# A change to a kernel

A Trainium2 kernel in raw Bass. Each change is traced through the code before it is run; then its result is given, and at the end why.

## The inputs

From the reference program:

~~~python
D_MODEL = 2048
BATCH = 1
SEQ = 256
DEPTH = 2
DEC_BATCH = 8
DEC_SEQ = 1
PAST_LEN = 2048
PAGE_SIZE = 128
N_EVEN = (DEPTH + 1) // 2
N_ODD = DEPTH // 2
EPS = 1e-6
NEG_INF = -1e30
A_HEADS = 16
A_KV_HEADS = 4
A_GROUP = A_HEADS // A_KV_HEADS
HEAD_DIM = 64
A_WIDTH = A_HEADS * HEAD_DIM
A_KV_WIDTH = A_KV_HEADS * HEAD_DIM
WINDOW = 128
SWA_BLOCK = 128
ROPE_THETA = 10000.0
CONV_DIM = D_MODEL // 2
CONV_W = 3
GLA_HEADS = 4
GLA_WIDTH = D_MODEL // 2
GLA_DV = GLA_WIDTH // GLA_HEADS
GLA_DK = GLA_DV // 2
GLA_K_WIDTH = GLA_HEADS * GLA_DK
GLA_RANK = 16
GLA_TAU = 16.0
GLA_CHUNK = 64
POOL_DIM = D_MODEL // 2
POOL_WINDOWS = (2, 4, 8, 16)
POOL_GROUPS = 4
POOL_GDIM = POOL_DIM // POOL_GROUPS
POOL_BUF = 15
D_FF = -(-8 * D_MODEL // (3 * 256)) * 256
EVEN_IN = A_WIDTH + 2 * A_KV_WIDTH + 3 * CONV_DIM
EVEN_OUT = A_WIDTH + CONV_DIM
ODD_IN = 2 * GLA_K_WIDTH + 2 * GLA_WIDTH + GLA_RANK + POOL_DIM
ODD_OUT = GLA_WIDTH + POOL_DIM
~~~

The reference program's inputs, by name, type and shape:

~~~text
x_prompt: float32 [1, 256, 2048]
x_sample: float32 [8, 1, 2048]
cache_swa_k: float32 [1, 8, 128, 4, 64]
cache_swa_v: float32 [1, 8, 128, 4, 64]
state_conv: float32 [1, 8, 2, 1024]
state_gla: float32 [1, 8, 4, 128, 256]
state_pool: float32 [1, 8, 15, 1024]
norm_mix: float32 [2, 2048]
norm_ffn: float32 [2, 2048]
w_in_even: float32 [1, 2048, 4608]
w_out_even: float32 [1, 2048, 2048]
q_norm: float32 [1, 64]
k_norm: float32 [1, 64]
attn_sinks: float32 [1, 16]
conv_w: float32 [1, 3, 1024]
w_in_odd: float32 [1, 2048, 4112]
w_out_odd: float32 [1, 2048, 2048]
w_alpha_up: float32 [1, 16, 512]
b_alpha: float32 [1, 512]
gla_out_norm: float32 [1, 256]
w_pool: float32 [1, 4, 256, 256]
pool_scale: float32 [1, 1024]
w_gate: float32 [2, 2048, 5632]
w_up: float32 [2, 2048, 5632]
w_down: float32 [2, 5632, 2048]
~~~

## The kernel

This version passes the check below. Parts that the changes do not touch are left out, as marked.

~~~python
from contextlib import ExitStack
import numpy as np
import concourse.bass as bass
from concourse import mybir
F32 = mybir.dt.float32
F32R = mybir.dt.float32r
BF16 = mybir.dt.bfloat16
I32 = mybir.dt.int32
ALU = mybir.AluOpType
ACT = mybir.ActivationFunctionType
AX = mybir.AxisListType.X
P = 128
D = 2048
TP, NB = 256, 8
T = TP + NB
KC = D // P
FF = 5632
FC = FF // P
HD, NH, NKV, GRP = 64, 16, 4, 4
PAST = 2048
EPS = 1e-6
GH, GDK, GDV = 4, 128, 256
# ... lines 23 to 27 left out
RING = 4
AHEAD = 3
IN_UNITS = KC // 2
EVEN_GROUPS = 9
ATT = 31
U_EVEN = 0
U_OUT_E = U_EVEN + EVEN_GROUPS * IN_UNITS
U_FFN0 = U_OUT_E + 4 * IN_UNITS
GU_ITERS = FF // COLS
DN_UNITS = FC // 2
U_DN0 = U_FFN0 + GU_ITERS * 2 * IN_UNITS
U_ODD = U_DN0 + 4 * DN_UNITS
U_OUT_O = U_ODD + 8 * IN_UNITS + 2
# ... lines 41 to 43 left out
G_EVEN = 0
G_OUT_E = G_EVEN + EVEN_GROUPS
G_FFN0 = G_OUT_E + 4
G_DN0 = G_FFN0 + 2 * GU_ITERS
G_ODD = G_DN0 + 4
G_OUT_O = G_ODD + 9
G_FFN1 = G_OUT_O + 4
G_DN1 = G_FFN1 + 2 * GU_ITERS
V_MIX, V_FFN, V_CONV, V_PSC, V_BAL, V_GLA, V_Q, V_K = 0, 32, 64, 88, 96, 100, 102, 103
# ... lines 53 to 68 left out
    half = HD // 2
# ... lines 70 to 92 left out
def decoder_step(nc, a, o):
# ... lines 94 to 97 left out
    with ctx:
# ... lines 99 to 101 left out
        def put(name, shape, at, dt=F32):
            size = 1
            for s in shape[1:]:
                size *= s
            size *= 2 if dt == BF16 else 4
            used[name] = (at, at + size)
            return nc.alloc_sbuf_tensor_at(name, shape, dt, offset=at)
        def after(name):
            return (used[name][1] + 31) // 32 * 32
# ... lines 111 to 116 left out
        hh = put("hh", [P, FC, T], after("wlo"), F32R)
        hl = put("hl", [P, FC, T], after("hh"), F32R)
        sqs = put("sqs", [P, 2, 4, T], after("hl"))
        acc4, sq4 = sqs[:, 0, :, :], sqs[:, 1, :, :]
        gbuf = put("gbuf", [P, 4, T], after("sqs"))
        ubuf = put("ubuf", [P, 4, T], after("gbuf"))
        rstd = put("rstd", [P, T], after("ubuf"))
        seed = put("seed", [P, T], after("rstd"))
        ones = put("ones", [P, P], after("seed"))
        cst = put("cst", [P, C_ALL], after("ones"))
        vec = put("vec", [P, NVEC], after("cst"))
        maskb = put("maskb", [P, 2 * P], after("vec"), BF16)
# ... lines 129 to 135 stand in the diff
        rot = cst[:, C_ROT:C_ROT + P]
        ya, yb = used["hh"][0], used["hl"][0]
        reg_a, end_a = ya + KC * T * 4, used["hh"][1]
        reg_b, end_b = yb + KC * T * 4, used["hl"][1]
# ... lines 140 to 161 left out
        yh, yl = hh, hl
        vtok = put("vtok", [P, 2, 1024], ya)
        oF = put("oF", [P, 8, T], yb)
# ... lines 165 to 173 left out
        zr = put("zr", [16, T], after("attS"))
# ... lines 175 to 187 left out
        ps = ctx.enter_context(nc.psum_tensor("ps", [P, 8, 512], F32))
        psf = ps[:, :, :].rearrange("p b n -> p (b n)")
        raw_full = [sem(f"raw_full{s}") for s in range(RING)]
        raw_up = [sem(f"raw_up{s}") for s in range(RING)]
        hi_done = sem("hi_done")
        lo_done = sem("lo_done")
        units_done = sem("units_done")
        tile_done = sem("tile_done")
        evac_t = sem("evac_t")
        evac_g = sem("evac_g")
# ... lines 198 to 201 left out
        sq_done = sem("sq_done")
        acc_sum = sem("acc_sum")
        acc_done = sem("acc_done")
        ss_done = sem("ss_done")
        std_done = sem("std_done")
# ... lines 207 to 210 left out
        hid_done = sem("hid_done")
# ... lines 212 to 219 left out
        ms_done = sem("ms_done")
# ... lines 221 to 286 left out
        sg_silu = sem("sg_silu")
        oc_ok = sem("oc_ok")
        och = sem("och")
# ... lines 290 to 304 left out
        small_ok = sem("small_ok")
        evac_y = sem("evac_y")
        d_y = [sem("d_y0"), sem("d_y1")]
        def at_turn(eng, i, step, first):
            if i is None:
                return first
            return i * step + first if isinstance(i, int) else eng.snap(i * step + first)
# ... lines 312 to 319 left out
        def split_hi(act, n, i=None, step=0, up=None):
# ... lines 321 to 326 left out
            act.wait_ge(raw_full[n % RING], landed)
            if up is not None:
                act.wait_ge(raw_up[n % RING], up)
            if n >= RING:
                act.wait_ge(units_done, free)
# ... lines 332 to 334 left out
        def split_lo(dve, n, i=None, step=0):
            if beyond(n, i, step):
                return
            dve.wait_ge(hi_done, at_turn(dve, i, step, n + 1))
            for dst, src, hi in zip(pieces(wlo, n, True), pieces(raw, n), pieces(whi, n, True)):
                ins = dve.tensor_tensor(dst, src, hi.bitcast(F32), ALU.subtract)
            ins.then_inc(lo_done, 1)
        block = ctx.enter_context(nc.Block())
        @block.sync
        def _(sp):
# ... lines 345 to 389 left out
            for base in ODD_COLS:
                if base is None:
                    for j in range(2):
                        sp.wait_ge(lo_done, n - RING + 1)
                        sp.dma_start(raw[:, n % RING, :].rearrange("p (k n) -> p k n", k=8),
                                     w_odd[8 * P * j:8 * P * (j + 1), ZR:ZR + P].rearrange("(k p) n -> p k n", p=P)
                                     ).then_inc(raw_full[n % RING], 16)
# ... lines 397 to 414 left out
        def _(pe):
            def unit(n, yhi, ylo, k0, bank, first, last, i=None, step=0, taken=None, single=False):
                pe.wait_ge(lo_done, at_turn(pe, i, step, n + 1))
                s = n % RING
                for t in range(4):
                    if taken is not None and t < 3:
                        pe.wait_ge(evac_t, taken[0] + t)
                    if taken is not None and t == 3:
                        pe.wait_ge(evac_g, taken[1])
                    for kk in range(2):
                        c = kk * COLS + t * P
                        for m, (w, r) in enumerate(((whi, yhi), (whi, ylo), (wlo, yhi))):
                            mm = pe.matmul(ps[:, bank + t, 0:T], w[:, s, c:c + P], r[:, k0 + kk, :],
                                           start=first and kk == 0 and m == 0, stop=last and kk == 1 and m == 2)
                    if single and last and t < 3:
                        mm.then_inc(tile_done, 1)
                mm.then_inc(units_done, 1)
            def norm_sum(m):
                if m == 0:
                    pe.wait_ge(acc_done, 3)
                    chunks = 4
                else:
                    pe.wait_ge(acc_sum, m)
# ... lines 438 to 457 left out
            def kv_T():
                pe.wait_ge(qk_ready, 3)
                pe.wait_ge(evac_g, G_EVEN + 3)
# ... lines 461 to 528 left out
            for u in range(EVEN_GROUPS * IN_UNITS):
# ... lines 530 to 534 left out
                unit(U_EVEN + u, xh, xl, 2 * j, 0, j == 0, j == IN_UNITS - 1, single=True,
                     taken=(3 * g - 2, G_EVEN + g) if g and j == 0 else None)
# ... lines 537 to 545 left out
                i, at = divmod(u - ATT, 4)
# ... lines 547 to 560 left out
            def out_proj(U, G, order, tiles, even):
                with pe.Fori(0, 2, 1) as i:
                    for h in range(2):
                        for j in range(IN_UNITS):
                            if j == 0:
                                pe.wait_ge(evac_g, at_turn(pe, i, 2, G - 1) if h == 0 else at_turn(pe, i, 2, G))
                            if h == 1 and j == 0 and not even:
                                pe.wait_ge(ostd, 1)
                            if even and h == 0 and j in (0, 2):
                                pe.wait_ge(conv_l, 1 + j // 2)
                            if even and h == 0 and j == 3:
                                pe.wait_ge(o_done, 9)
                            if not even and h == 0 and j in (0, 2):
                                pe.wait_ge(pml, 4 + 2 * j)
                            if not even and h == 0 and j in (4, 6):
                                pe.wait_ge(ocl, j // 2 - 1)
                            taken = None
                            if h == 0 and j == 0:
                                taken = (tiles - 2, at_turn(pe, i, 1, G))
                            unit(U + IN_UNITS * h + j, yh, yl, 2 * order[j], 4 * h, j == 0, j == IN_UNITS - 1,
                                 i=i, step=2 * IN_UNITS, taken=taken)
            def ffn(layer, U, G, m):
                def gate_up(i, peeled):
                    for h in range(2):
                        for j in range(IN_UNITS):
                            if j == 0:
                                pe.wait_ge(evac_g, at_turn(pe, i, 2, G - 1 + h))
                            if peeled and h == 0:
                                pe.wait_ge(xl_done, 4 * m + j // 2 + 1)
                            if peeled and h == 1 and j == 0:
                                pe.wait_ge(rstd_done, m + 1)
                            unit(U + IN_UNITS * h + j, xh, xl, 2 * j, 4 * h, j == 0, j == IN_UNITS - 1,
                                 i=i, step=2 * IN_UNITS)
                            if peeled and h == 0 and j == 5:
                                pe.wait_ge(evac_g, G)
                                norm_sum(m)
                gate_up(None, True)
                with pe.Fori(1, GU_ITERS, 1) as i:
# ... lines 599 to 615 stand in the diff
                pe.wait_ge(evac_g, G_ODD + 2)
                pe.wait_ge(d_odd, 16)
                for h in range(GH):
                    mm = pe.matmul(ps[:, 4 + h, 0:T], wup[:, h * P:(h + 1) * P], zr[:, :], start=True, stop=True)
# ... lines 620 to 638 left out
            def v_T(half):
                pe.wait_ge(evac_g, G_ODD + 4 + half)
# ... lines 641 to 660 left out
            def gla_out(h):
# ... lines 662 to 667 left out
                for e in range(2):
                    for n in range(NCH):
                        r, q = CH * (n % 2), n // 2
                        out = ps[:, 4 if n % 2 == 0 else 7, e * P + q * CH:e * P + (q + 1) * CH]
                        c0 = h * GDV + e * P
# ... lines 673 to 713 left out
            def out_sum():
# ... lines 715 to 717 left out
                for h in range(GH):
                    for e in range(2):
                        q = 2 * (h % 2) + e
                        mm = pe.matmul(ps[:, 4 + h, 0:T], ones[:, :], (sq4 if h < 2 else acc4)[:, q, :], start=e == 0, stop=e == 1)
                mm.then_inc(oss, 1)
            tiles_before = 3 * EVEN_GROUPS
            for q, (col, s0) in enumerate(zip(ODD_COLS, ODD_FIRST)):
                G = G_ODD + q
                units = IN_UNITS if col is not None else 2
                for j in range(units):
                    s = s0 + j
# ... lines 729 to 739 stand in the diff
                        if q == 0:
# ... lines 741 to 750 stand in the diff
                    if s == 10:
                        pe.wait_ge(std_done, 3)
                        gate_rank()
                    if s == 20:
# ... lines 755 to 780 left out
        def _(act):
            steps = [0]
            def own(ins):
                steps[0] += 1
                ins.then_inc(ac, 1)
                act.wait_ge(ac, steps[0])
# ... lines 787 to 789 left out
            def norm_prep(m, g, G, base, i=None):
                taken = at_turn(act, i, 2, G + 1)
                added = 3 * m + max(g - 1, 0) if i is None else at_turn(act, i, 1 + g, 3 * m)
                c0 = 4 * g
                if m:
                    act.wait_ge(evac_g, taken)
                else:
                    act.wait_ge(d_x[g], 16)
                if i is not None or g > 1:
                    act.wait_ge(acc_done, added)
                c = c0 if i is None else act.snap(i * 8 + c0)
                for t in range(2 if m == g == 0 else 0, 4):
                    ins = act.activation(xh[:, c0 + t, :] if i is None else xh[:, bass.ds(c + t, 1), :],
                                         x[:, c0 + t, :] if i is None else x[:, bass.ds(c + t, 1), :], ACT.Copy,
                                         scale=vec[:, base + c0 + t:base + c0 + t + 1] if i is None
                                         else vec[:, bass.ds(c + base + t, 1)])
                ins.then_inc(xh_done, 1)
                slot = slice(min(g, 1), min(g, 1) + 1) if i is None or g else bass.ds(i, 1)
                act.activation(sqs[:, slot, :, :].rearrange("p o c t -> p (o c t)"),
                               (x[:, c0:c0 + 4, :] if i is None else x[:, bass.ds(c, 4), :]).rearrange("p c t -> p (c t)"),
                               ACT.Square).then_inc(sq_done, 1)
            def inverse_root(r, v, sums, count):
                own(act.activation(r, sums, ACT.Ln, scale=1.0 / count, bias=eps[:, :]))
                act.activation(r, r, ACT.Exp, scale=-0.5)
                return act.activation(v, sums, ACT.Identity, scale=1.0 / count, bias=eps[:, :])
# ... lines 815 to 820 stand in the diff
                ins = act.activation(xh[:, t, :], x[:, t, :], ACT.Copy, scale=vec[:, V_MIX + t:V_MIX + t + 1])
            ins.then_inc(xh_first, 1)
            split_hi(act, 0)
            norm_prep(0, 0, 0, V_MIX)
            split_hi(act, 1)
            split_hi(act, 2)
            norm_prep(0, 1, 1, V_MIX)
# ... lines 828 to 831 left out
            def exps(i):
# ... lines 833 to 841 left out
                act.activation(small[:, b + 16:b + 20], small[:, b + 8:b + 12], ACT.Exp).then_inc(exp_done, 1)
            def take_pT(i):
# ... lines 844 to 847 left out
                act.activation(pT[:, 0:nkb, :], ps[:, 6:6 + nkb, :], ACT.Copy).then_inc(pT_ok, 1)
            def out_hi(i):
                q, kv, p, r, nk = item(i)
                act.wait_ge(pv_done, i + 1)
                act.activation(yh[r:r + HD, 4 * p:4 * p + 4, q * P:(q + 1) * P],
                               ps[r:r + HD, 6, :].rearrange("p (g t) -> p g t", g=4), ACT.Copy).then_inc(oh_done, 1)
# ... lines 854 to 856 left out
            for u in range(EVEN_GROUPS * IN_UNITS):
# ... lines 858 to 863 left out
                if u == 5:
                    act.wait_ge(ms_done, 2)
                    root(0)
                if u == 14:
                    act.wait_ge(d_cst, 16)
                    act.activation(maskb[:, :], cst[:, C_MASK:C_MASK + 2 * P], ACT.Copy).then_inc(maskb_ok, 1)
                    act.activation(identb[:, :], ident, ACT.Copy).then_inc(maskb_ok, 1)
# ... lines 871 to 876 left out
                if u in (10, 11, 12, 13):
                    r, p = divmod(u - 10, 2)
                    src = a["attn_sinks"][0, 8 * p + 4 * r:8 * p + 4 * r + 4].unsqueeze(1).unsqueeze(2)
                    at = HD * r + 32 * p
                    act.dma_start(sink_col[at:at + 32, :], src.broadcast_to([4, NB, 1])).then_inc(d_sink, 16)
# ... lines 882 to 885 left out
                for q, (c0, nq) in enumerate(((0, 4), (4, 4), (8, 2))):
                    if u == IN_UNITS * q + 7:
                        act.wait_ge(evac_g, G_EVEN + q + 1)
                        if q:
                            act.wait_ge(qnorm, q)
                        act.activation(sq4[:, 0:nq, :], qk[:, c0:c0 + nq, :], ACT.Square).then_inc(qsq, 1)
                    if u == IN_UNITS * q + 9:
                        act.wait_ge(qss, q + 1)
                        inverse_root(ubuf[:, 0:nq, :], sq4[:, 0:nq, :], ps[:, 4:4 + nq, 0:T], HD).then_inc(qstd, 1)
                if u == 30:
                    act.wait_ge(kv_ps, 1)
                    act.activation(vT[:, :, :].rearrange("p q c -> p (q c)"), ps[:, 4, :], ACT.Copy).then_inc(kv_tok, 1)
                if u == 33:
                    act.wait_ge(qk_ready, 3)
                    act.wait_ge(evac_g, G_EVEN + 3)
                    act.dma_start(o_kv[:, 0, :, :], qk[:, 8:10, P:T]).then_inc(d_out, 16)
                    act.dma_start(o_kv[:, 1, :, :], vF[:, :, P:T]).then_inc(d_out, 16)
                for h in range(2):
                    if u == (48, 71)[h]:
                        act.wait_ge(conv_y, h + 1)
                        act.activation(yh[:, 8 + 4 * h:12 + 4 * h, :], gbuf[:, :, :], ACT.Copy).then_inc(conv_h, 1)
                i, at = divmod(u - ATT, 4)
# ... lines 908 to 915 left out
                if u == 64:
                    act.wait_ge(sS_done, 1)
                    act.activation(sT[:, :], ps[:, 4, 0:P], ACT.Copy).then_inc(sT_ok, 1)
                if u == 65:
# ... lines 920 to 922 left out
                    act.activation(small[:, 52:53], small[:, 50:51], ACT.Exp).then_inc(eS_done, 1)
                if u == 67:
                    act.wait_ge(pTS_ps, 1)
                    act.activation(pTS[:, :], ps[:, 6, 0:192], ACT.Copy).then_inc(pTS_ok, 1)
                if u == 69:
                    act.wait_ge(oS_ok, 1)
                    act.activation(yh[:, 0:8, TP:T], prod[:, :].rearrange("p (c b) -> p c b", c=8), ACT.Copy).then_inc(oh_done, 1)
                if u == 70:
                    conv_rows(1)
            def out_proj(U, G, m, base, split_rows):
                with act.Fori(0, 2, 1) as i:
                    for h in range(2):
                        for j in range(IN_UNITS):
                            n = U + IN_UNITS * h + j + AHEAD
                            up = (16 * (h + 1), 32) if split_rows and (j + AHEAD) in ATTN_UNITS else None
                            split_hi(act, n, i=i, step=2 * IN_UNITS, up=up)
                        norm_prep(m, h, G + h, base, i=i)
            def ffn(layer, U, G, m):
                def gate_up(i, peeled):
                    for k in range(2 * IN_UNITS):
# ... lines 943 to 945 left out
                        if k == IN_UNITS - 1:
                            act.wait_ge(evac_g, at_turn(act, i, 2, G + 1))
                            act.activation(gbuf[:, :, :], gbuf[:, :, :], ACT.Silu).then_inc(silu_done, 1)
                    act.wait_ge(h_ready, at_turn(act, i, 1, 11 * layer + 1))
                    dst = hh[:, 0:4, :] if i is None else hh[:, bass.ds(act.snap(i * 4), 4), :]
                    act.activation(dst, ubuf[:, :, :], ACT.Copy).then_inc(hh_done, 1)
# ... lines 952 to 954 left out
                U2, G2 = U + 2 * IN_UNITS * GU_ITERS, G + 2 * GU_ITERS
# ... lines 956 to 962 left out
                for k in range(4 * DN_UNITS):
                    split_hi(act, U2 + k + AHEAD)
                    q, at = divmod(k, DN_UNITS)
                    if q and at == 2:
                        act.wait_ge(evac_g, G2 + q)
# ... lines 968 to 973 left out
            act.wait_ge(evac_g, G_ODD)
            act.wait_ge(units_done, U_ODD)
# ... lines 976 to 994 left out
            def pool_rows(half):
                hs = slice(4 * half, 4 * half + 4)
                act.wait_ge(evac_g, G_ODD + 6 + half)
                act.dma_start(o_pp[:, hs, :], ext[:, :, TP:TP + PB]).then_inc(d_pt[0], 16)
                act.dma_start(o_ps[:, hs, :], pst[:, hs, :]).then_inc(d_pt[1], 16)
            for s in range(U_OUT_O - U_ODD):
# ... lines 1001 to 1006 left out
                if s == 12:
                    own(act.activation(sq4[:, :, :], sq4[:, :, :], ACT.Exp, scale=-1.0))
                    act.activation(sq4[:, :, :], sq4[:, :, :], ACT.Ln, bias=ones[:, 0:1]).then_inc(ln_ok, 1)
                if s == 15:
                    act.wait_ge(b_ok, 1)
                    act.activation(acc4[:, :, :], gbuf[:, :, :], ACT.Exp, scale=1.0 / 16)
                    act.activation(sq4[:, :, :], gbuf[:, :, :], ACT.Exp, scale=-1.0 / 16).then_inc(eb_ok, 1)
# ... lines 1014 to 1053 left out
                for half in range(2):
                    if s == 42 + 8 * half:
                        pool_rows(half)
                    if 44 + 8 * half <= s < 48 + 8 * half:
                        c = 4 * half + s - 44 - 8 * half
# ... lines 1059 to 1070 stand in the diff
                if s == 57:
# ... lines 1072 to 1077 stand in the diff
            out_proj(U_OUT_O, G_OUT_O, 3, V_FFN + KC, False)
            act.wait_ge(d_go[0], 32)
            act.wait_ge(d_go[1], 32)
            act.wait_ge(d_gso[0], 64)
            act.wait_ge(d_gso[1], 64)
# ... lines 1083 to 1098 left out
        def _(dve):
            steps = [0]
            def own(ins):
                steps[0] += 1
                ins.then_inc(dv, 1)
                dve.wait_ge(dv, steps[0])
            def norm_rest(r, c0, base, i=None):
                dve.wait_ge(xh_done, at_turn(dve, i, 2, r + 1))
                if r == 0:
                    dve.wait_ge(d_x[0], 16)
                c = c0 if i is None else dve.snap(i * 8 + c0)
                for t in range(2 if r == 0 else 0, 4):
                    at = slice(c0 + t, c0 + t + 1) if i is None else bass.ds(c + t, 1)
# ... lines 1112 to 1117 stand in the diff
                return dve.scalar_tensor_tensor(out, scratch, 1.5, r, ALU.add, ALU.mult)
            def norm_factor(m):
                dve.wait_ge(std_done, m + 1)
                refine(seed[:, :], acc4[:, 0, :], acc4[:, 1, :], rstd[:, :]).then_inc(rstd_done, 1)
                dve.wait_ge(rstd_done, m + 1)
            def take(G, dst, scale, tiles=4, done=None):
                for t in range(tiles):
                    if t == 3:
                        dve.wait_ge(units_done, done)
                    else:
                        dve.wait_ge(tile_done, take.tiles + t + 1)
                    ins = dve.tensor_tensor(dst(t), ps[:, t, 0:T], scale, ALU.mult)
                    ins.then_inc(evac_g if t == tiles - 1 else evac_t, 1)
# ... lines 1131 to 1134 left out
            for t in range(2):
                ins = dve.scalar_tensor_tensor(xl[:, t, :], x[:, t, :], vec[:, V_MIX + t:V_MIX + t + 1], xh[:, t, :].bitcast(F32),
# ... lines 1137 to 1146 left out
            def row_max(i):
# ... lines 1148 to 1153 left out
                dve.tensor_tensor(small[:, b + 8:b + 12], small[:, b + 4:b + 8], sink_row[:, 4 * kv:4 * kv + 4],
                                  ALU.add).then_inc(negm_done, 1)
            def normalise(i):
# ... lines 1157 to 1161 left out
                dve.tensor_tensor(prob[:, i % 2, :, 0:nk], prob[:, i % 2, :, 0:nk],
                                  small[:, b + 20:b + 24].unsqueeze(2).broadcast_to([P, GRP, nk]), ALU.mult).then_inc(pn_done, 1)
            def out_lo(i):
                q, kv, p, r, nk = item(i)
                dve.wait_ge(oh_done, i + 1)
                at = (slice(r, r + HD), slice(4 * p, 4 * p + 4), slice(q * P, (q + 1) * P))
                dve.tensor_tensor(yl[at], ps[r:r + HD, 6, :].rearrange("p (g t) -> p g t", g=4), yh[at].bitcast(F32),
                                  ALU.subtract).then_inc(o_done, 1)
            def conv(h, j):
                for t in range(4):
                    w = vec[:, V_CONV + 8 * j + 4 * h + t:V_CONV + 8 * j + 4 * h + t + 1]
                    for dst, src in ((gbuf[:, t, 0:TP], conv_in[:, t, j:j + TP]),
                                     (gbuf[:, t, TP:T], conv_in[:, t, 258 + NB * j:266 + NB * j])):
                        if j == 0:
                            ins = dve.tensor_scalar(dst, src, w, None, ALU.mult)
                        else:
                            ins = dve.scalar_tensor_tensor(dst, src, w, dst, ALU.mult, ALU.add)
                own(ins)
            for u in range(EVEN_GROUPS * IN_UNITS):
                done = U_EVEN + u + 1
# ... lines 1182 to 1187 stand in the diff
                    norm_rest(2, 8, V_MIX)
                if u == 2:
                    norm_rest(3, 12, V_MIX)
                if u == 16:
# ... lines 1192 to 1199 left out
                if j == IN_UNITS - 1:
                    if g < 3:
                        take(G_EVEN + g, lambda t: qk[:, 4 * g + t, :] if 4 * g + t < 10 else vF[:, t - 2, :], rstd[:, :], done=done)
                    else:
# ... lines 1204 to 1206 left out
                        elif part == 1:
                            take(G_EVEN + g, lambda t: ubuf[:, t, :], rstd[:, :], done=done)
                            dve.wait_ge(evac_g, G_EVEN + g + 1)
# ... lines 1210 to 1216 left out
                        else:
                            take(G_EVEN + g, lambda t: ubuf[:, t, :], rstd[:, :], done=done)
                if j == IN_UNITS - 1:
                    split_lo(dve, U_EVEN + u + AHEAD)
                for h in range(2):
                    if u == (48, 71)[h]:
                        dve.wait_ge(evac_g, G_EVEN + 6 + 3 * h)
                        dve.tensor_tensor(gbuf[:, :, :], ubuf[:, :, :], gbuf[:, :, :], ALU.mult).then_inc(conv_y, 1)
                    if u == (50, 71)[h]:
# ... lines 1226 to 1234 stand in the diff
                    if u == IN_UNITS * q + 10:
                        dve.wait_ge(qstd, q + 1)
                        own(refine(ubuf[:, 0:n, :], sq4[:, 0:n, :], gbuf[:, 0:n, :], ubuf[:, 0:n, :]))
                        dve.scalar_tensor_tensor(qk[:, cs, :], qk[:, cs, :], gain, ubuf[:, 0:n, :], ALU.mult, ALU.mult).then_inc(qnorm, 1)
                    if u == IN_UNITS * q + 13:
# ... lines 1240 to 1242 left out
                        dve.tensor_tensor(gbuf[:, 0:n, :], ps[:, 4:4 + n, 0:T], sin, ALU.mult)
                        own(dve.tensor_tensor(qk[:, cs, :], qk[:, cs, :], cos, ALU.mult))
                        dve.tensor_tensor(qk[:, cs, :], qk[:, cs, :], gbuf[:, 0:n, :], ALU.add).then_inc(qk_ready, 1)
                        dve.wait_ge(qk_ready, q + 1)
                i, at = divmod(u - ATT, 4)
# ... lines 1248 to 1259 left out
                if u == 63:
                    for p in range(2):
                        k = qk[:, 8 + p, TP:T].unsqueeze(1).broadcast_to([P, 4, NB])
                        ins = dve.tensor_tensor(prod[:, 32 * p:32 * p + 32].rearrange("p (c b) -> p c b", c=4),
                                                qk[:, 4 * p:4 * p + 4, TP:T], k, ALU.mult)
                    ins.then_inc(prod_ok, 1)
                if u == 65:
                    dve.wait_ge(sR_done, 1)
                    own(dve.reduce_max(small[:, 48:49], ps[:, 5, 0:P + 1], AX))
                    own(dve.scalar_tensor_tensor(small[:, 49:50], small[:, 48:49], -HD ** -0.5, nsink_col[:, :], ALU.mult, ALU.min))
                    dve.tensor_tensor(small[:, 50:51], small[:, 49:50], sink_col[:, :], ALU.add).then_inc(nS_done, 1)
                if u == 66:
                    dve.wait_ge(eS_done, 1)
                    own(dve.tensor_tensor(small[:, 51:52], small[:, 51:52], small[:, 52:53], ALU.add))
# ... lines 1274 to 1279 stand in the diff
                    for p in range(2):
                        v = vF[:, p, TP:T].unsqueeze(1).broadcast_to([P, 4, NB])
                        ins = dve.tensor_tensor(prod[:, 32 * p:32 * p + 32].rearrange("p (c b) -> p c b", c=4),
                                                pTS[:, P + 32 * p:P + 32 * p + 32].rearrange("p (c b) -> p c b", c=4), v, ALU.mult)
                    own(ins)
                    for r in range(2):
# ... lines 1286 to 1288 left out
                        ins = dve.tensor_tensor(sums, mine, sums, ALU.add)
                    ins.then_inc(oS_ok, 1)
                if u == 69:
                    dve.wait_ge(oh_done, 9)
# ... lines 1293 to 1318 stand in the diff
                            dve.wait_ge(units_done, at_turn(dve, i, 2 * IN_UNITS, U + IN_UNITS))
                            dve.tensor_tensor(gbuf[:, :, :], ps[:, 0:4, 0:T], scale, ALU.mult).then_inc(evac_g, 1)
                    dve.wait_ge(units_done, at_turn(dve, i, 2 * IN_UNITS, U + 2 * IN_UNITS))
                    dve.tensor_tensor(ubuf[:, :, :], ps[:, 4:8, 0:T], scale, ALU.mult).then_inc(evac_g, 1)
                    evac_g_then = at_turn(dve, i, 2, G + 2)
                    silu_done_then = at_turn(dve, i, 1, it + 1)
                    dve.wait_ge(evac_g, evac_g_then)
                    dve.wait_ge(silu_done, silu_done_then)
                    dve.tensor_tensor(ubuf[:, :, :], ubuf[:, :, :], gbuf[:, :, :], ALU.mult).then_inc(h_ready, 1)
                    at = slice(0, 4) if i is None else bass.ds(dve.snap(i * 4), 4)
                    dve.wait_ge(hh_done, at_turn(dve, i, 1, it + 1))
                    dve.tensor_tensor(hl[:, at, :], ubuf[:, :, :], hh[:, at, :].bitcast(F32), ALU.subtract).then_inc(hid_done, 1)
                gate_up(None, True)
# ... lines 1332 to 1345 stand in the diff
                        split_lo(dve, U2 + DN_UNITS * q + j + AHEAD)
                    h = q % 2
                    stage = (gbuf, ubuf)[h]
                    if q > 1:
                        dve.wait_ge(d_y[h], 16)
                    if q < 3:
                        dve.wait_ge(units_done, U2 + DN_UNITS * (q + 1))
                        dve.tensor_tensor(stage[:, :, :], ps[:, 4 * h:4 * h + 4, 0:T], x[:, 4 * q:4 * q + 4, :],
                                          ALU.add).then_inc(evac_g, 1)
# ... lines 1355 to 1365 stand in the diff
            def gla_states(h):
                dve.wait_ge(dl_ps, h + 1)
                if h >= 2:
                    dve.wait_ge(go_ps, h - 1)
                    dve.wait_ge(d_go[h % 2], 16)
                own(dve.tensor_copy(st[:, h % 2, 0, :], ps[:, 5, 0:GDV]))
                for n in range(1, NCH):
                    ins = dve.scalar_tensor_tensor(st[:, h % 2, n, :], st[:, h % 2, n - 1, :],
                                                   acc4[:, h, CH * n + CH - 1:CH * n + CH],
# ... lines 1375 to 1378 left out
            def dec_state(q):
# ... lines 1380 to 1382 left out
                for k in range(2):
                    h = 2 * hp + k
                    ins = dve.scalar_tensor_tensor(sgl[:, q % 4, k, :], sgl[:, q % 4, k, :], acc4[:, h, TP + b:TP + b + 1],
                                                   ps[:, 5 + q % 2, k * GDV:(k + 1) * GDV], ALU.mult, ALU.add)
                ins.then_inc(sg_ok, 1)
            def window_means(g):
# ... lines 1389 to 1399 left out
                own(dve.reduce_sum(small[:, 0:16].rearrange("p (c b) -> p c b", c=2),
                                   pst[:, 2 * g:2 * g + 2, :].rearrange("p c (b j) -> p c b j", b=NB)[:, :, :, 16 - w:16], AX))
                dve.tensor_tensor(dmix[:, :, 0:16], dmix[:, :, 0:16], u[:, :, 0:16], ALU.subtract)
                dve.scalar_tensor_tensor(dmix[:, :, TP:T], small[:, 0:16].rearrange("p (c b) -> p c b", c=2), 1.0 / w, new,
                                         ALU.mult, ALU.subtract).then_inc(dmix_ok, 1)
            for s in range(U_OUT_O - U_ODD):
                done = U_ODD + s + 1
# ... lines 1407 to 1419 stand in the diff
                    if q == 4:
                        dve.wait_ge(vt_ps, 1)
                    take(G_ODD + q, lambda t: vf[:, t, :], rstd[:, :], done=done)
                if q in (5, 6):
# ... lines 1424 to 1427 left out
                    for t in range(4):
                        if t == 3:
                            dve.wait_ge(units_done, done)
                        else:
                            dve.wait_ge(tile_done, take.tiles + t + 1)
                        dve.tensor_tensor(ext[:, t, PB:PB + TP], ps[:, t, 0:TP], rstd[:, 0:TP], ALU.mult)
                        dve.tensor_tensor(pst[:, 4 * (q - 5) + t, PB::16], ps[:, t, TP:T], rstd[:, TP:T], ALU.mult
                                          ).then_inc(evac_g if t == 3 else evac_t, 1)
# ... lines 1436 to 1452 left out
                if s == 14:
                    dve.wait_ge(d0_ok, 3)
                    flat = [z[:, :, :].rearrange("p h t -> p (h t)") for z in (gbuf, d0, acc4)]
                    dve.tensor_tensor_scan(flat[0], flat[1], flat[2], 0.0, ALU.mult, ALU.add).then_inc(b_ok, 1)
                if s == 17:
                    scale = GDK ** -0.5
                    dve.wait_ge(eb_ok, 1)
                    dve.wait_ge(evac_g, G_ODD + 3)
# ... lines 1461 to 1463 left out
                    dve.tensor_tensor(sq4[:, :, :], kg[:, :, :], sq4[:, :, :], ALU.mult).then_inc(kd_ok, 1)
# ... lines 1465 to 1498 left out
                for half in range(2):
                    if s == 42 + 8 * half:
                        window_means(2 * half)
                    if 44 + 8 * half <= s < 48 + 8 * half:
                        c = 4 * half + s - 44 - 8 * half
                        dve.wait_ge(pmh, c + 1)
                        dve.scalar_tensor_tensor(yl[:, 8 + c, :], ps[:, 4, 0:T], vec[:, V_PSC + c:V_PSC + c + 1],
                                                 yh[:, 8 + c, :].bitcast(F32), ALU.mult, ALU.subtract).then_inc(pml, 1)
                    if s == 45 + 8 * half:
                        window_means(2 * half + 1)
                    if s == 60 + 2 * half:
                        for t in range(4):
                            c = 4 * half + t
                            ins = dve.scalar_tensor_tensor(oF[:, c, :], oF[:, c, :], vec[:, V_GLA + c % 2:V_GLA + c % 2 + 1],
                                                           vf[:, c // 2, :], ALU.mult, ALU.mult)
                        own(ins)
                    hs = slice(4 * half, 4 * half + 4)
# ... lines 1516 to 1526 stand in the diff
            steps = [0]
            def own(ins):
# ... lines 1529 to 1552 stand in the diff
            pool.wait_ge(ms_done, 2)
            pool.memset(d0[:, :, 0:TP:CH], 0.0).then_inc(d0_ok, 2)
            pool.memset(d0[:, :, TP:T], 0.0).then_inc(d0_ok, 1)
            def window_sums(g):
                w, cp = WIN[g], 2 * (g % 2)
                pool.wait_ge(evac_g, G_ODD + 6 + g // 2)
# ... lines 1559 to 1564 left out
                while k < w:
                    n -= k
                    dst = tree[:, lvl, :, 0:n]
                    ins = pool.tensor_tensor(dst, src[:, :, 0:n], src[:, :, k:k + n], ALU.add)
                    k *= 2
                    if k < w:
                        own(ins)
                    src, lvl = dst, 1 - lvl
# ... lines 1573 to 1579 stand in the diff
        "w_gate", "w_up", "w_down"]
_SENT = ["cache_swa_k", "cache_swa_v", "state_gla", "w_in_even", "w_out_even", "attn_sinks", "w_in_odd", "w_out_odd",
         "w_alpha_up", "w_pool", "w_gate", "w_up", "w_down"]
_OUTS = [(P, KC, T), (P, 2, 2, T - P), (NB, P - 1, NKV, HD), (NB, P - 1, NKV, HD), (P, 8, 26), (1, 1, GH, GDK, GDV),
# ... lines 1584 to 1589 left out
def kernel(**inputs):
# ... lines 1591 to 1605 left out
    y, kv, k_old, v_old, conv, gp, gs, pp, pst = (r.results[0][f"out_{i}"] for i in range(len(_OUTS)))
# ... lines 1607 to 1610 left out
    conv = unchunked(conv)
# ... lines 1612 to 1614 left out
~~~

## The check

Each version is built for the chip and then run in the instruction-level simulator with its race detector on. The run must end, and the outputs must be finite and agree with the reference within bounds. A version can fail by a data race, a semaphore race, a deadlock, NaN or inf, wrong values, a read of memory that it has not written, or a refusal by the build. The simulator fills memory that was never written with NaN and refuses most reads of bytes that still belong to an earlier tile.

## Change 1, to the kernel above

~~~diff
--- before.py
+++ after.py
@@ -129,7 +129,8 @@
         identb = put("identb", [P, P], after("maskb"), BF16)
         eps = put("eps", [P, 1], after("identb"))
         small = put("small", [P, 64], after("eps"))
-        spare = after("small")
+        small_a = put("small_a", [P, 1], after("small"))
+        spare = after("small_a")
         assert spare <= 229344
         ident = cst[:, C_ID:C_ID + P]
         blk = cst[:, C_BLK:C_BLK + P]
@@ -599,17 +600,16 @@
                     gate_up(i, False)
                 U2, G2 = U + 2 * IN_UNITS * GU_ITERS, G + 2 * GU_ITERS
                 hid = GU_ITERS * (layer + 1)
-                with pe.Fori(0, 2, 1) as i:
-                    for h in range(2):
-                        for j in range(DN_UNITS):
-                            if j == 0:
-                                pe.wait_ge(evac_g, at_turn(pe, i, 2, G2 - 1 + h))
-                            if h == 0 and j == 0:
-                                pe.wait_ge(hid_done, hid - 1)
-                            if h == 0 and j == 20:
-                                pe.wait_ge(hid_done, hid)
-                            unit(U2 + DN_UNITS * h + j, hh, hl, 2 * j, 4 * h, j == 0, j == DN_UNITS - 1,
-                                 i=i, step=2 * DN_UNITS, single=layer == 1 and h == 1)
+                for q in range(4):
+                    for j in range(DN_UNITS):
+                        if j == 0:
+                            pe.wait_ge(evac_g, G2 - 1 + q)
+                        if q == 0 and j == 0:
+                            pe.wait_ge(hid_done, hid - 1)
+                        if q == 0 and j == 20:
+                            pe.wait_ge(hid_done, hid)
+                        unit(U2 + DN_UNITS * q + j, hh, hl, 2 * j, 4 * (q % 2), j == 0, j == DN_UNITS - 1,
+                             single=layer == 1 and q == 3)
             out_proj(U_OUT_E, G_OUT_E, OUT_E_ORDER, 3 * EVEN_GROUPS, True)
             ffn(0, U_FFN0, G_FFN0, 1)
             def gate_rank():
@@ -729,11 +729,9 @@
                     n = U_ODD + s
                     if col is None:
                         pe.wait_ge(lo_done, n + 1)
-                        if j == 0:
-                            pe.wait_ge(evac_t, tiles_before - 2)
                         for k in range(8):
                             for m, (w, r) in enumerate(((whi, xh), (whi, xl), (wlo, xh))):
-                                mm = pe.matmul(ps[0:80, 0, 0:T], w[:, n % RING, k * P:k * P + 80], r[:, 8 * j + k, :],
+                                mm = pe.matmul(ps[0:80, 7, 0:T], w[:, n % RING, k * P:k * P + 80], r[:, 8 * j + k, :],
                                                start=j == k == m == 0, stop=j == 1 and k == 7 and m == 2)
                         mm.then_inc(units_done, 1)
                     else:
@@ -741,10 +739,8 @@
                             pe.wait_ge(xl_done, 8 + j // 2 + 1)
                         if q == 0 and j == 0:
                             pe.wait_ge(evac_g, G - 1)
-                        if q == 2 and j == 0:
-                            pe.wait_ge(evac_g, G)
                         unit(n, xh, xl, 2 * j, 0, j == 0, j == IN_UNITS - 1, single=True,
-                             taken=(tiles_before - 2, G) if q > 2 and j == 0 else None)
+                             taken=(tiles_before - 2, G if q > 2 else G_ODD + 1) if q > 1 and j == 0 else None)
                     if s == 5:
                         pe.wait_ge(evac_g, G_ODD)
                         norm_sum(2)
@@ -815,6 +811,8 @@
             def root(m):
                 act.wait_ge(ss_done, m + 1)
                 inverse_root(seed[:, :], acc4[:, 0, :], ps[:, 4, 0:T], D).then_inc(std_done, 1)
+            act.wait_ge(ms_done, 1)
+            own(act.activation(small_a[:, :], eps[:, :], ACT.Copy))
             act.wait_ge(d_vec, 16)
             act.wait_ge(d_first, 16)
             for t in range(2):
@@ -1059,12 +1057,6 @@
                         act.wait_ge(pm_ps, c + 1)
                         act.activation(yh[:, 8 + c, :], ps[:, 4, 0:T], ACT.Copy,
                                        scale=vec[:, V_PSC + c:V_PSC + c + 1]).then_inc(pmh, 1)
-                    if s == 57 + 8 * half:
-                        act.wait_ge(evac_g, G_ODD + 8 + half)
-                        act.activation(gbuf[:, :, :], gbuf[:, :, :], ACT.Silu).then_inc(sg_silu, 1)
-                    if s == (62, 65)[half]:
-                        act.wait_ge(oc_ok, half + 1)
-                        act.activation(yh[:, 4 * half:4 * half + 4, :], oF[:, 4 * half:4 * half + 4, :], ACT.Copy).then_inc(och, 1)
                 if s == 56:
                     act.wait_ge(so_ps, 16)
                     own(act.activation(oF[:, :, TP:T], ps[:, 7, 0:64].rearrange("p (c b) -> p c b", c=8), ACT.Copy))
@@ -1072,6 +1064,13 @@
                     act.wait_ge(kd_ok, 1)
                     act.activation(sq4, oF[:, 0:4, :], ACT.Square)
                     act.activation(acc4, oF[:, 4:8, :], ACT.Square).then_inc(osq, 1)
+                if s in (57, 65):
+                    act.wait_ge(evac_g, G_ODD + 8 + (s - 57) // 8)
+                    act.activation(gbuf[:, :, :], gbuf[:, :, :], ACT.Silu).then_inc(sg_silu, 1)
+                for half in range(2):
+                    if s == (62, 65)[half]:
+                        act.wait_ge(oc_ok, half + 1)
+                        act.activation(yh[:, 4 * half:4 * half + 4, :], oF[:, 4 * half:4 * half + 4, :], ACT.Copy).then_inc(och, 1)
                 if s == 58:
                     act.wait_ge(oss, 1)
                     inverse_root(vf[:, :, :], ubuf[:, :, :], ps[:, 4:8, 0:T], GDV).then_inc(ostd, 1)
@@ -1112,6 +1111,15 @@
                     g = vec[:, base + c0 + t:base + c0 + t + 1] if i is None else vec[:, bass.ds(c + base + t, 1)]
                     ins = dve.scalar_tensor_tensor(xl[:, at, :], x[:, at, :], g, xh[:, at, :].bitcast(F32), ALU.mult, ALU.subtract)
                 ins.then_inc(xl_done, 1)
+            def add_squares(m, g):
+                dve.wait_ge(sq_done, 4 * m + g + 1)
+                if g > 1:
+                    dve.wait_ge(acc_done, 3 * m + g - 1)
+                dve.tensor_tensor(acc4, acc4, sq4, ALU.add).then_inc(acc_done, 1)
+                if g == 3 and m:
+                    dve.wait_ge(acc_done, 3 * m + 3)
+                    own(dve.tensor_tensor(acc4[:, 0:2, :], acc4[:, 0:2, :], acc4[:, 2:4, :], ALU.add))
+                    dve.tensor_tensor(acc4[:, 0, :], acc4[:, 0, :], acc4[:, 1, :], ALU.add).then_inc(acc_sum, 1)
             def refine(r, v, scratch, out):
                 own(dve.tensor_tensor(scratch, r, r, ALU.mult))
                 own(dve.scalar_tensor_tensor(scratch, scratch, -0.5, v, ALU.mult, ALU.mult))
@@ -1182,6 +1190,10 @@
                 g, j = divmod(u, IN_UNITS)
                 if j < IN_UNITS - 1:
                     split_lo(dve, U_EVEN + u + AHEAD)
+                if u == 0:
+                    dve.wait_ge(small_ok, 1)
+                if u in (0, 2, 4):
+                    add_squares(0, u // 2 + 1)
                 if u == 5:
                     norm_factor(0)
                 if u == 0:
@@ -1226,9 +1238,6 @@
                         dve.wait_ge(conv_h, h + 1)
                         dve.tensor_tensor(yl[:, 8 + 4 * h:12 + 4 * h, :], gbuf[:, :, :],
                                           yh[:, 8 + 4 * h:12 + 4 * h, :].bitcast(F32), ALU.subtract).then_inc(conv_l, 1)
-                for h, first in enumerate((40, 64)):
-                    if 0 <= u - first < 3:
-                        conv(h, u - first)
                 for q, (c0, n) in enumerate(((0, 4), (4, 4), (8, 2))):
                     cs = slice(c0, c0 + n)
                     gain = vec[:, V_Q:V_Q + 1] if q < 2 else vec[:, V_K:V_K + 1]
@@ -1274,6 +1283,9 @@
                     own(dve.reciprocal(small[:, 53:54], small[:, 51:52]))
                     own(dve.tensor_scalar(pS[:, 0:P + 1], pS[:, 0:P + 1], small[:, 53:54], None, ALU.mult))
                     dve.tensor_scalar(dg[:, :], dg[:, :], pS[:, P:P + 1], None, ALU.mult).then_inc(pS_ok, 1)
+                for h, first in enumerate((40, 64)):
+                    if 0 <= u - first < 3:
+                        conv(h, u - first)
                 if u == 68:
                     dve.wait_ge(pvS, 1)
                     dve.wait_ge(pTS_ok, 1)
@@ -1293,26 +1305,29 @@
                     dve.wait_ge(oS_ok, 1)
                     dve.tensor_tensor(yl[:, 0:8, TP:T], prod[:, :].rearrange("p (c b) -> p c b", c=8),
                                       yh[:, 0:8, TP:T].bitcast(F32), ALU.subtract).then_inc(o_done, 1)
-            def residual(G, U, c0, i):
-                h = (c0 // 4) % 2
-                c = dve.snap(i * 8 + c0)
-                dve.wait_ge(units_done, at_turn(dve, i, residual.step, U + 1))
-                at = bass.ds(c, 4)
-                dve.tensor_tensor(x[:, at, :], ps[:, 4 * h:4 * h + 4, 0:T], x[:, at, :], ALU.add).then_inc(evac_g, 1)
-            def out_proj(U, G, r0, base):
-                residual.step = 2 * IN_UNITS
-                with dve.Fori(0, 2, 1) as i:
-                    for h in range(2):
-                        for j in range(IN_UNITS):
-                            split_lo(dve, U + IN_UNITS * h + j + AHEAD, i=i, step=2 * IN_UNITS)
-                        residual(G + h, U + IN_UNITS * (h + 1) - 1, 4 * h, i)
-                        norm_rest(r0 + h, 4 * h, base, i=i)
+            def residual(done, q):
+                h = q % 2
+                dve.wait_ge(units_done, done)
+                dve.tensor_tensor(x[:, 4 * q:4 * q + 4, :], ps[:, 4 * h:4 * h + 4, 0:T], x[:, 4 * q:4 * q + 4, :],
+                                  ALU.add).then_inc(evac_g, 1)
+            def down(U, units, m, base):
+                for q in range(4):
+                    for j in range(units):
+                        split_lo(dve, U + units * q + j + AHEAD)
+                        if q > 1 and j == 2:
+                            add_squares(m, q - 1)
+                    residual(U + units * (q + 1), q)
+                    norm_rest(4 * m + q, 4 * q, base)
+            def out_proj(U, m, base):
+                down(U, IN_UNITS, m, base)
             def ffn(layer, U, G, m):
                 scale = rstd[:, :].unsqueeze(1).broadcast_to([P, 4, T])
                 it = 11 * layer
                 def gate_up(i, peeled):
                     for k in range(2 * IN_UNITS):
                         split_lo(dve, U + k + AHEAD, i=i, step=2 * IN_UNITS)
+                        if peeled and k == 2:
+                            add_squares(m, 3)
                         if peeled and k == 5:
                             norm_factor(m)
                         if k == IN_UNITS - 1:
@@ -1332,14 +1347,8 @@
                 with dve.Fori(1, GU_ITERS, 1) as i:
                     gate_up(i, False)
                 U2, G2 = U + 2 * IN_UNITS * GU_ITERS, G + 2 * GU_ITERS
-                residual.step = 2 * DN_UNITS
                 if layer == 0:
-                    with dve.Fori(0, 2, 1) as i:
-                        for h in range(2):
-                            for j in range(DN_UNITS):
-                                split_lo(dve, U2 + DN_UNITS * h + j + AHEAD, i=i, step=2 * DN_UNITS)
-                            residual(G2 + h, U2 + DN_UNITS * (h + 1) - 1, 4 * h, i)
-                            norm_rest(8 + h, 4 * h, V_MIX + KC, i=i)
+                    down(U2, DN_UNITS, 2, V_MIX + KC)
                     return
                 for q in range(4):
                     for j in range(DN_UNITS):
@@ -1355,11 +1364,11 @@
                         continue
                     for t in range(4):
                         if t < 3:
-                            dve.wait_ge(tile_done, take.tiles + 3 + t + 1)
+                            dve.wait_ge(tile_done, take.tiles + t + 1)
                         else:
                             dve.wait_ge(units_done, U_END)
                         dve.tensor_tensor(stage[:, t, :], ps[:, 4 + t, 0:T], x[:, 12 + t, :], ALU.add).then_inc(evac_y, 1)
-            out_proj(U_OUT_E, G_OUT_E, 4, V_FFN)
+            out_proj(U_OUT_E, 1, V_FFN)
             ffn(0, U_FFN0, G_FFN0, 1)
             take.tiles = 3 * EVEN_GROUPS
             group_end = {s0 + (IN_UNITS if c is not None else 2) - 1: q for q, (c, s0) in enumerate(zip(ODD_COLS, ODD_FIRST))}
@@ -1407,13 +1416,15 @@
                 q = group_end.get(s)
                 if q is None:
                     split_lo(dve, U_ODD + s + AHEAD)
+                if s == 2:
+                    add_squares(2, 3)
                 if s == 5:
                     norm_factor(2)
                 if q == 0:
                     take(G_ODD, lambda t: qg[:, t, :], rstd[:, :], done=done)
                 if q == 1:
                     dve.wait_ge(units_done, done)
-                    dve.tensor_tensor(zr[:, :], ps[0:16, 0, 0:T], rstd[0:16, :], ALU.mult).then_inc(evac_g, 1)
+                    dve.tensor_tensor(zr[:, :], ps[0:16, 7, 0:T], rstd[0:16, :], ALU.mult).then_inc(evac_g, 1)
                 if q == 2:
                     take(G_ODD + 2, lambda t: kg[:, t, :], rstd[:, :], done=done)
                 if q in (3, 4):
@@ -1516,11 +1527,11 @@
                     if s == (61, 65)[half]:
                         dve.wait_ge(sg_silu, half + 1)
                         dve.tensor_tensor(oF[:, hs, :], oF[:, hs, :], gbuf[:, :, :], ALU.mult).then_inc(oc_ok, 1)
-                    if s == (63, 65)[half]:
+                    if s == 65:
                         dve.wait_ge(och, half + 1)
                         dve.wait_ge(oc_ok, half + 1)
                         dve.tensor_tensor(yl[:, hs, :], oF[:, hs, :], yh[:, hs, :].bitcast(F32), ALU.subtract).then_inc(ocl, 1)
-            out_proj(U_OUT_O, G_OUT_O, 12, V_FFN + KC)
+            out_proj(U_OUT_O, 3, V_FFN + KC)
             ffn(1, U_FFN1, G_FFN1, 3)
         @block.gpsimd
         def _(pool):
@@ -1529,24 +1540,10 @@
                 steps[0] += 1
                 ins.then_inc(pl, 1)
                 pool.wait_ge(pl, steps[0])
-            def add_squares(m):
-                for g in range(1, 4):
-                    pool.wait_ge(sq_done, 4 * m + g + 1)
-                    if g > 1:
-                        pool.wait_ge(acc_done, 3 * m + g - 1)
-                    pool.tensor_tensor(acc4, acc4, sq4, ALU.add).then_inc(acc_done, 1)
-                if m == 0:
-                    return
-                pool.wait_ge(acc_done, 3 * m + 3)
-                own(pool.tensor_tensor(acc4[:, 0:2, :], acc4[:, 0:2, :], acc4[:, 2:4, :], ALU.add))
-                pool.tensor_tensor(acc4[:, 0, :], acc4[:, 0, :], acc4[:, 1, :], ALU.add).then_inc(acc_sum, 1)
             pool.memset(eps[:, :], EPS).then_inc(ms_done, 1)
             pool.memset(ones[:, :], 1.0).then_inc(ms_done, 1)
             pool.wait_ge(ms_done, 2)
             pool.memset(small[:, :], 0.0).then_inc(small_ok, 1)
-            add_squares(0)
-            add_squares(1)
-            add_squares(2)
             pool.wait_ge(evac_g, G_ODD)
             pool.wait_ge(units_done, U_ODD)
             own(pool.memset(d0[:, :, :], 1.0))
@@ -1573,7 +1570,6 @@
                 ins.then_inc(tree_ok, 1)
             for g in range(4):
                 window_sums(g)
-            add_squares(3)
 _INS = ["x_prompt", "x_sample", "cache_swa_k", "cache_swa_v", "state_conv", "state_gla", "state_pool",
         "norm_mix", "norm_ffn", "w_in_even", "w_out_even", "q_norm", "k_norm", "attn_sinks", "conv_w",
         "w_in_odd", "w_out_odd", "w_alpha_up", "b_alpha", "gla_out_norm", "w_pool", "pool_scale",
~~~

### Trace

1. Hunks in order.
 - `small_a` [P,1] after `small`; `spare` moves 32 B.
 - PE down loop: Fori becomes four static `q`; tile_done only from q=3 of layer 1.
 - PE rank group: bank 0 becomes bank 7; its evac_t wait goes. The q=2 group waits through `taken`.
 - ACT: ms_done wait and a Copy eps→small_a; silu and och code moves at s=57..65.
 - DVE: `add_squares`, called at u=0,2,4, in `down`, at k=2 and at s=2; small_ok wait; conv moved later within a trip.
 - DVE residual, out_proj and layer-0 down are static; final tile_done count is 3 lower; zr is read from bank 7; the first ocl moves from s=63 to s=65.
 - Pool: add_squares deleted.

2. `small_a`. Lines 111-116 and C_ALL are left out, so no total can be formed; growth is 32 B. The operand is fp32 SBUF to SBUF, legal on ScalarE. Could `ms_done >= 1` be met by the `ones` memset? Both increments come from Pool. The Trainium skill (GPSIMD reference) says an instruction completes only when all eight cores are done, and each core takes instruction N+1 after its share of N. The second therefore cannot complete first, and eps is written. No printed line reads small_a.

3. PE down. Old wait: 2i + G2-1+h. New: G2-1+q, giving G2-1, G2, G2+1, G2+2, the same. Unit index U2+22q+j equals the old i·44+22h+j. Banks 0-3, 4-7, 0-3, 4-7. The hid_done waits were `h == 0` on both i and are monotone, so q=0 alone covers them.

4. tile_done. Previously q=1 and q=3 of layer 1 both added 3, and DVE waited for `take.tiles + 3 + t + 1`. Now only q=3 adds 3, and DVE waits for `take.tiles + t + 1`. The counts agree.

5. Bank 7 for the rank group, s=8,9. Earlier user: layer 0's q=3 residual reads banks 4-7 and raises evac_g to G_ODD; PE waits for that at s=5. norm_sum(2)'s result is in bank 4, where ACT root reads `ps[:, 4, 0:T]`. Later user: gate_rank at s=10 writes `ps[:, 4 + h, 0:T]`, with bank 7 at h=3. It begins with `pe.wait_ge(evac_g, G_ODD + 2)`. q=0's take gives G_ODD+1 and the zr read gives G_ODD+2, so bank 7 has been read by then. The root read of bank 4 is covered by `std_done, 3`.

6. Is q=2 safe on banks 0-3? After nine even groups evac_t is 27, and q=0 raises it to 30. The removed wait on `tiles_before - 2` guarded bank 0 at q=1, which needs 28, so tiles_before is 30 there; the rank group takes no tiles. At q=2 PE waits for 28, 29, 30 and, for t=3, `evac_g >= G_ODD+1`, which is q=0's last tile. Each bank has been read before it is written. PE may now write bank 0 while DVE reads bank 7; these are different banks.

7. ACT at s=57. The squares now precede silu. They wait for kd_ok and read oF; silu waits for evac_g G_ODD+8, DVE's group ending at s=57. No printed DVE line needs sg_silu before s=61. At s=65: silu waits for G_ODD+9, then och 2 waits for oc_ok 2. Formulas: (57-57)//8=0, (65-57)//8=1.

8. DVE at s=65, half 0: och≥1 (ACT s=62), oc_ok≥1 (DVE s=61), then writes yl[0:4]. yl starts at yb, where oF also starts, so this is an exact in-place subtract, and ACT's read of oF is covered by och. Half 1: sg_silu 2, multiply, och 2, write, ocl 2. PE needs ocl 1 and 2 only at out_proj j=4 and 6, and DVE at s=65 needs only units through U_ODD+66. No cycle.

9. Adding squares, m=0. DVE u=0: split_lo(3), small_ok, then add g=1 (sq_done≥2), then norm_rest(2). ACT's norm_prep(0,2) waits for acc_done≥1 before its xh write, and the add precedes norm_rest(2), so that pair closes. u=2: add g=2 (sq_done≥3, acc_done≥1), then norm_rest(3), whose producer needs acc_done≥2. u=4: add g=3. Question: does split_lo(3), needing hi_done 4, sit ahead of the add while ACT does norm_prep(0,2) before split_hi(3)? ACT's lines 828-831 and 858-863 are left out. The printed preludes split units 0-2 and prepare groups 0 and 1, and DVE takes group 2 after split_lo(3); nothing printed shows the reverse order.

10. m=1. `down` with units 8: q=2, j=2 adds g=1 (sq_done≥6, acc_done≥3 already); q=3, j=2 adds g=2 (sq_done≥7, acc_done≥4). ACT's in-loop wait is 3m for i=0, then 3m+1 and 3m+2 for i=1. Its norm_prep for q=2 follows residual 2, by which time add g=1 is issued; q=3 follows add g=2. k=2 of ffn adds g=3 (sq_done≥8, acc_done≥5), waits for acc_done 6, folds with own, and raises acc_sum to 1. PE's norm_sum(1) follows unit 5, whose lo part was split at k=2 before the add. norm_factor is at k=5, after it. m=2 uses s=2 before PE's s=5; m=3 matches m=1.

11. sq4 and acc4 hazards. ACT rewrites sq4 for g=2 only after acc_done 3m+1. DVE's own read-after-writes carry semaphore waits, one of the cures that the VectorE page names. norm_rest numbers 4m+q give 4, 8, 12 as the old calls did. Residual thresholds U+units(q+1) match the old ones.

12. What did Pool's acc_done carry besides sums? Pool's order put the ones and small memsets before it. DVE now waits for small_ok≥1, raised after Pool's `ms_done, 2`, before its first acc_done; PE reading ones after acc_done 3 is ordered through that. ACT root(0) has its own ms_done 2. Pool's d0 memset is still behind evac_g G_ODD and units_done U_ODD.

13. Conv. At u=40-42 and 64-66 it runs after the other blocks of its trip. It reads conv_in and writes gbuf; the next gbuf use is at u=48 or 71. It raises only dv through own, whose counter follows issue order. The u=65/66 operations have their own sR_done, eS_done and own waits.

14. No fault is found. The riskiest new access is DVE's add into acc4, closed by the sq_done/acc_done waits and `dve.wait_ge(small_ok, 1)`. The bank 7 group is closed by `evac_g, G_ODD` and `G_ODD + 2`. The residual doubt is ACT's unseen order at u=0. The forecast is a pass.

Verdict before the run: it passes the check (chance of passing: 82 in 100).

### Result

The version passed the check. It also gave the right result on a Trainium2 chip.

## Why change 1 passed

A near version failed with a data race:

~~~text
PsumBankConflict: PSUM bank conflict (core 0): PE WRITE(ps) and the earlier Activation READ(ps) both use PSUM bank 4, partitions 0-31, and nothing orders them: the earlier instruction is Activation instruction #587 and engine PE is only synchronized with Activation instructions through #584.
Prior Instruction I-14327 : ACT Activation out=[dt.float32@sqs_57_set:[[2112, 128], [1, 264]]] in=[dt.float32@ps_set+2048:[[4096, 128], [1, 264]], dt.float32@eps_67_set:[[1, 128], [1, 1]], 0.00048828125, 0] func=ActivationFunctionType.Identity  update:S[std_done]++1
[cut]
~~~

From that version to this one:

~~~diff
--- before.py
+++ after.py
@@ -732,5 +732,5 @@
                         for k in range(8):
                             for m, (w, r) in enumerate(((whi, xh), (whi, xl), (wlo, xh))):
-                                mm = pe.matmul(ps[0:80, 4, 0:T], w[:, n % RING, k * P:k * P + 80], r[:, 8 * j + k, :],
+                                mm = pe.matmul(ps[0:80, 7, 0:T], w[:, n % RING, k * P:k * P + 80], r[:, 8 * j + k, :],
                                                start=j == k == m == 0, stop=j == 1 and k == 7 and m == 2)
                         mm.then_inc(units_done, 1)
@@ -1425,5 +1425,5 @@
                 if q == 1:
                     dve.wait_ge(units_done, done)
-                    dve.tensor_tensor(zr[:, :], ps[0:16, 4, 0:T], rstd[0:16, :], ALU.mult).then_inc(evac_g, 1)
+                    dve.tensor_tensor(zr[:, :], ps[0:16, 7, 0:T], rstd[0:16, :], ALU.mult).then_inc(evac_g, 1)
                 if q == 2:
                     take(G_ODD + 2, lambda t: kg[:, t, :], rstd[:, :], done=done)
~~~

The place most easily broken is the PSUM bank of the rank group at s=8 and 9. Before s=8 `norm_sum(2)` has put the sum of squares in bank 4, and ACT's `root` reads `ps[:, 4, 0:T]` twice, in Ln and in the Identity that raises `std_done`. PE's first direct wait on that read is `pe.wait_ge(std_done, 3)` at s=10, after the rank group, and none of its waits up to the first matmul at s=8 covers the read. So bank 4 is not free at s=8; bank 7 is. Its last reader before, layer 0's q=3 `residual`, raises evac_g to G_ODD, and PE takes `pe.wait_ge(evac_g, G_ODD)` at s=5. The next writer printed, `ps[:, 4 + h, 0:T]` at h=3, follows `pe.wait_ge(evac_g, G_ODD + 2)`, raised by the `zr` read.

The near version differs only in writing and reading bank 4. Its message names a PE write and the Activation Identity with scale 0.00048828125 (1/2048) that updates `std_done`: the root read, with nothing ordering PE behind it. It does not name the matmul; the rank group is the likely one, since only its lines differ. The rule, two engines on one bank and quadrant must be ordered, stands in the message and the PSUM skill page.

The trace in hindsight. The forecast was right. Step 5 decided it: it put bank 7's earlier reader behind the wait at s=5 and saw that norm_sum's result sits in bank 4. It did not say that `std_done, 3` comes only at s=10, after the rank group, which is why bank 4 would fail.

Step 10's waits are right. The code gives `at_turn(act, i, 1 + g, 3 * m)`: for g=0 3m, then 3m+1; for g=1 3m, then 3m+2, which are the values that the step lists.

Steps 2 and 9 rested on left-out lines (C_ALL; ACT's 828-831 and 858-863). The pass settles both doubts for the simulator, and the chip run gave the right result.

To carry over. When a matmul group moves to another PSUM bank, find that bank's last reader on every engine and check that the writing engine waits for it before the first write, not merely before a later group.
